# A change to a kernel

A Trainium2 kernel in raw Bass. Each change is traced through the code before it is run; then its result is given, and at the end why.

## The inputs

From the reference program:

~~~python
D_MODEL = 1024
BATCH = 1
SEQ = 2048
DEPTH = 1
CHUNK = 64
Q_BLOCK = 128
N_MEM = 256
EPS = 1e-6
ROPE_THETA = 500000.0
SB_HEADS = 8
SB_HEAD_DIM = D_MODEL // 16
SB_WIDTH = SB_HEADS * SB_HEAD_DIM
DF_HEADS = 4
DF_QK_DIM = D_MODEL // 32
DF_V_DIM = 2 * DF_QK_DIM
DF_WIDTH = DF_HEADS * DF_V_DIM
DF_ROT_DIMS = DF_QK_DIM // 4
MEM_HEADS = 4
MEM_HEAD_DIM = D_MODEL // 16
MEM_WIDTH = MEM_HEADS * MEM_HEAD_DIM
MIX_WIDTH = SB_WIDTH + DF_WIDTH + MEM_WIDTH
PROJ_SIZES = (SB_WIDTH, SB_WIDTH, SB_WIDTH, SB_WIDTH,
              2 * DF_HEADS * DF_QK_DIM, 2 * DF_HEADS * DF_QK_DIM,
              DF_WIDTH, DF_WIDTH,
              MEM_WIDTH, MEM_WIDTH)
PROJ_WIDTH = sum(PROJ_SIZES)
kernel_name = 'hymba_stickbreak_diffattn_memxattn_block'
_drawn_inputs = setup_inputs
def setup_inputs(seed: int = 0) -> dict:
    key = jax.random.key(seed)
    ks = jax.random.split(key, 12)
    f32 = jnp.float32
    x = jax.random.normal(ks[0], (BATCH, SEQ, D_MODEL), f32)
    mem = jax.random.normal(ks[1], (BATCH, N_MEM, D_MODEL), f32)
    offset = jax.random.randint(ks[2], (BATCH, 1), 0, 4096, dtype=jnp.int32)
    positions = (offset + jnp.arange(SEQ, dtype=jnp.int32)[None, :]).astype(jnp.int32)
    w_in = jax.random.normal(ks[3], (DEPTH, D_MODEL, PROJ_WIDTH), f32) * D_MODEL ** -0.5
    w_mem_kv = jax.random.normal(ks[4], (DEPTH, D_MODEL, 2 * MEM_WIDTH), f32) * D_MODEL ** -0.5
    w_out = jax.random.normal(ks[5], (DEPTH, MIX_WIDTH, D_MODEL), f32) * MIX_WIDTH ** -0.5
    g_pre = 1.0 + 0.02 * jax.random.normal(ks[6], (DEPTH, D_MODEL), f32)
    g_post = 1.0 + 0.02 * jax.random.normal(ks[7], (DEPTH, D_MODEL), f32)
    g_mem = 1.0 + 0.02 * jax.random.normal(ks[8], (DEPTH, D_MODEL), f32)
    g_subln = 1.0 + 0.02 * jax.random.normal(ks[9], (DEPTH, DF_V_DIM), f32)
    df_lambda = 0.1 * jax.random.normal(ks[10], (DEPTH, 4, DF_QK_DIM), f32)
    return {'x': x, 'mem': mem, 'positions': positions, 'w_in': w_in, 'w_mem_kv': w_mem_kv,
            'w_out': w_out, 'g_pre': g_pre, 'g_post': g_post, 'g_mem': g_mem,
            'g_subln': g_subln, 'df_lambda': df_lambda}
def setup_inputs(seed=0):
    import zlib
    import numpy as np
    out = dict(_drawn_inputs(seed))
    spreads = {}
    factors = {'g_post': 4.056, 'g_mem': 8.0, 'g_subln': 5.688, 'df_lambda': 4.744}
    for name, (base, spread) in spreads.items():
        noise = np.random.default_rng([zlib.crc32(name.encode()), seed]).standard_normal(out[name].shape)
        drawn = base * np.exp(spread * noise) if base else spread * noise
        out[name] = __import__('jax').numpy.asarray(drawn.astype(out[name].dtype))
    for name, factor in factors.items():
        out[name] = (out[name] * factor).astype(out[name].dtype)
    return out
~~~

## The kernel

This version passes the check below. Parts that the changes do not touch are left out, as marked.

~~~python
from contextlib import ExitStack
import math
import numpy as np
import concourse.bass as bass
from concourse import mybir
F32 = mybir.dt.float32
F32R = mybir.dt.float32r
BF16 = mybir.dt.bfloat16
I32 = mybir.dt.int32
ACT = mybir.ActivationFunctionType
ALU = mybir.AluOpType
AXX = mybir.AxisListType.X
P = 128
D = 1024
S = 2048
DC = D // P
SB = S // P
TQ = 512
NT = S // TQ
NMEM = 256
EPS = 1e-6
HD = 64
SB_H, DF_H, M_H = 8, 4, 4
DQ = 32
V_W = (SB_H + DF_H) * HD
WIDE, NARROW = 256, 128
# ... lines 27 to 34 left out
SB_STEPS = [(t, kb, max(0, kb - 4 * t)) for t in range(NT) for kb in range(4 * t + 4)]
N_ST = len(SB_STEPS)
SB_LAST = {t: max(i for i, s in enumerate(SB_STEPS) if s[0] == t) for t in range(NT)}
Z_BANK = (0, 1, 2, 3, 6)
# ... lines 39 to 42 left out
X_ITEMS = ([("m", 0, n) for n in range(NT)] + [("d", 0, n) for n in range(NT)] + [("m", 1, n) for n in range(NT)]
           + [("d", h, n) for h in (1, 2, 3) for n in range(NT)])
N_X = len(X_ITEMS) // NT
X_SLOT = (-1, -1, 1, 2, 4, 5, 7, 8, 11, 12, 13, 16, 18, 19, 20, 21, 23, 24, 25, 26, 28, 29, 30, 31)
X_AT = {s: [e for e in range(len(X_ITEMS)) if X_SLOT[e] == s] for s in range(-3, 40)}
X_D = [e for e, item in enumerate(X_ITEMS) if item[0] == "d"]
# ... lines 49 to 51 left out
N_SL = DF_H * SB // 2
UNITS = 6
GROUPS = (4, 4, 3, 3, 3)
GROUP_AT = tuple(sum(GROUPS[:g]) for g in range(len(GROUPS)))
N_GR = len(GROUPS)
PAIR = (SB + 1) * P
KEYS = 8 * P
# ... lines 59 to 61 left out
def df_units(s):
    h, big, small = df_pair(s)
    return ([(big, 0, 0, KEYS, m) for m in range(2)] + [(big, KEYS, KEYS, (big + 1) * P - KEYS, m) for m in range(2)]
            + [(small, (big + 1) * P, 0, (small + 1) * P, m) for m in range(2)])
def df_blocks(s, g):
    h, big, small = df_pair(s)
# ... lines 68 to 73 left out
def build(nc, x, mem, positions, w_wide, w_narrow, w_out, g_pre, g_post, g_mem, g_subln,
          df_lambda, const_sq, const_col, out):
    ctx = ExitStack()
    with ctx:
        def sb(name, shape, dt, stack=ctx):
            return stack.enter_context(nc.sbuf_tensor(name, shape, dt))
        def sem(name):
            return ctx.enter_context(nc.semaphore(name))
        def dram(name, shape):
            return nc.dram_tensor(name, shape, F32, kind="Internal").ap()
        v_scr = dram("v_scr", (SB_H + DF_H, S, HD))
        gate_scr = dram("gate_scr", (S, D))
        y_scr = dram("y_scr", (S, D))
        rot_scr = dram("rot_scr", (2, P, S))
        qk_scr = dram("qk_scr", (DF_H, 2, P, S))
        ident = sb("ident", [P, P], F32)
# ... lines 90 to 94 left out
        small = sb("small", [P, 256], F32)
        invf = small[:, 0:1]
        lam = small[:, 1:2]
        qk_scale = sb("qk_scale", [P, 1], F32)
        w_raw = sb("w_raw", [P, DC * WIDE], F32)
        with ExitStack() as a:
            p2 = sb("p2", [P, 2, PAIR], F32, a)
# ... lines 102 to 107 stand in the diff
        ring = sb("ring", [P, 6, TQ], F32)
        v1 = sb("v1", [P, SB, HD + 1], F32)
        acc = sb("acc", [P, 2, 4, HD], F32)
        ps = ctx.enter_context(nc.psum_tensor("ps", [P, 8, 512], F32))
        with ExitStack() as first:
            ht_hi = sb("ht_hi", [P, DC, S], F32R, first)
            ht_lo = sb("ht_lo", [P, DC, S], F32R, first)
# ... lines 115 to 119 left out
            with ExitStack() as a:
                ang = sb("ang", [P, S], F32, a)
                turns = sb("turns", [P, S], F32, a)
                red = sb("red", [P, S], F32, a)
                trig = sb("trig", [P, S], F32, a)
            with ExitStack() as a:
                sb_s = sb("sb_s", [P, S], F32R, a)
                sb_ma = sb("sb_ma", [P, S], F32R, a)
                sb_mb = sb("sb_mb", [P, S], F32R, a)
                sp_hi = sb("sp_hi", [P, 4, TQ], F32R, a)
# ... lines 130 to 139 left out
        with ExitStack() as last:
            wo_hi = sb("wo_hi", [P, DC, D], F32R, last)
            wo_lo = sb("wo_lo", [P, DC, D], F32R, last)
            with ExitStack() as a:
                df_q = sb("df_q", [P, 2, 2, S], F32R, a)
                df_k = sb("df_k", [P, 2, 2, S], F32R, a)
# ... lines 146 to 152 left out
            ob = sb("ob", [P, 2, D], F32, last)
            gpost_b = sb("gpost_b", [P, D], F32, last)
        mem_x, mem_h, mem_g = (ring[:, 2 * i:2 * i + 2, :].rearrange("p a b -> p (a b)") for i in range(3))
        gsub_b = small[:, 64:128]
        lam_in = small[:, 128:256]
        def w_hi(cols, dc):
            return w_hl[:, dc * cols:(dc + 1) * cols]
        def w_lo(cols, dc):
            return w_hl[:, (DC + dc) * cols:(DC + dc + 1) * cols]
        def raw(cols, dc):
            return w_raw[:, dc * cols:(dc + 1) * cols]
        spare = w_hl[:, 2 * DC * NARROW:].rearrange("p (a u n) -> p a u n", a=2, u=2)
# ... lines 165 to 170 stand in the diff
            return small[:, 128 + 32 * (s % 2) + k:128 + 32 * (s % 2) + k + n]
        def df_rc(b):
            return small[:, 192 + 4 * (b % 2):196 + 4 * (b % 2)]
        def df_tmp(k, n):
            return small[:, 200 + k:200 + k + n]
        cos_c = w_raw[:, DC * NARROW:DC * NARROW + TQ]
        sin_c = w_raw[:, DC * NARROW + TQ:DC * NARROW + 2 * TQ]
        def col(k, u, n=1):
            return small[:, 8 + 8 * k + 4 * u:8 + 8 * k + 4 * u + n]
        const_in, const_ok = sem("const_in"), sem("const_ok")
        x_in = [sem("x_in0"), sem("x_in1")]
        x_sq, x_var, x_ln, x_y0, x_nr, h_rows = (sem(n) for n in ("x_sq", "x_var", "x_ln", "x_y0", "x_nr", "h_rows"))
        ht_ps, ht_hi_ok, ht_lo_ok = sem("ht_ps"), sem("ht_hi_ok"), sem("ht_lo_ok")
        w_raw_in, w_hi_ok, w_lo_ok, w_free = sem("w_raw_in"), sem("w_hi_ok"), sem("w_lo_ok"), sem("w_free")
        vg_ps, vg_ok, vg_e, vg_ch = sem("vg_ps"), sem("vg_ok"), sem("vg_e"), sem("vg_ch")
        vg_out = [sem("vg_out0"), sem("vg_out1")]
        pos_in, trig_ch, trig_val, trig_out = sem("pos_in"), sem("trig_ch"), sem("trig_val"), sem("trig_out")
        sp_ps, sp_act, sp_dve = sem("sp_ps"), sem("sp_act"), sem("sp_dve")
        sb_z, sb_e, sb_ln, sb_sp, sb_hi, sb_lo, sb_cum, sb_w, sb_o, sb_acc, sb_ch = (
            sem("sb_" + n) for n in ("z", "e", "ln", "sp", "hi", "lo", "cum", "w", "o", "acc", "ch"))
        sb_zero = sem("sb_zero")
        sb_v, sb_yout = [sem("sb_v0"), sem("sb_v1")], [sem("sb_yout0"), sem("sb_yout1")]
        mm_in, mm_sq, mm_ch, mm_ln, mm_y0, mm_h, mm_ps, mm_hi, mm_lo, mm_kv, mm_ka, mm_kd = (
            sem("mm_" + n) for n in ("in", "sq", "ch", "ln", "y0", "h", "ps", "hi", "lo", "kv", "ka", "kd"))
        x_pj, m_qhi, m_qlo = sem("x_pj"), sem("m_qhi"), sem("m_qlo")
        m_s, m_mx, m_nm, m_p, m_t, m_pt, m_o, m_rc, m_y = (
            sem("m_" + n) for n in ("s", "mx", "nm", "p", "t", "pt", "o", "rc", "y"))
        m_yout = [sem("m_yout0"), sem("m_yout1")]
# ... lines 199 to 211 stand in the diff
        o_in, o_xr, o_out = ([sem(f"o_{n}{u}") for u in range(2)] for n in ("in", "xr", "out"))
        o_yg, o_tps, o_thi, o_tlo, o_ps, o_sq, o_ch, o_var, o_ln, o_y0, o_nr, o_n, o_fin = (
            sem("o_" + n) for n in ("yg", "tps", "thi", "tlo", "ps", "sq", "ch", "var", "ln", "y0", "nr", "n", "fin"))
        block = ctx.enter_context(nc.Block())
        y_rows = y_scr.rearrange("(t j p) n -> t p j n", j=4, p=P)
# ... lines 217 to 219 left out
        def _(sp):
# ... lines 221 to 223 left out
            sp.dma_start(small[:, 0:1], const_col).then_inc(const_in, 16)
            sp.dma_start(gpre_b[:], g_pre.broadcast_to((P, D))).then_inc(const_in, 16)
            sp.dma_start(gsub_b, g_subln.broadcast_to((P, HD))).then_inc(const_in, 16)
            sp.dma_start(lam_in, df_lambda.broadcast_to((P, 4 * DQ))).then_inc(const_in, 16)
# ... lines 228 to 288 left out
            sp.dma_start(mem_g, g_mem.broadcast_to((P, D))).then_inc(mm_in, 16)
# ... lines 290 to 295 left out
            def load_cos_sin(f):
# ... lines 297 to 299 left out
                n = X_ITEMS[X_D[f]][2]
                for q, dst in enumerate((cos_c, sin_c)):
                    sp.dma_start(dst, rot_scr[q, :, n * TQ:(n + 1) * TQ]).then_inc(df_cs, 16)
            def store_qk(f):
                _, h, n = X_ITEMS[X_D[f]]
                cols = slice(n * TQ, (n + 1) * TQ)
                sp.wait_ge(df_hi, f + 1)
                sp.dma_start(qk_scr[h, 0, :, cols], hi_tmp[:, f % 2, :].bitcast(F32)).then_inc(qk_out[f % 2], 16)
# ... lines 308 to 321 stand in the diff
            load_cos_sin(0)
            for slot in range(N_MT + 4):
                if slot - 1 in X_SPLIT and X_SPLIT[slot - 1] + 1 < N_X:
                    k = X_SPLIT[slot - 1] + 1
                    sp.wait_ge(w_lo_ok, (C_X + k) * DC)
                    sp.dma_start(w_raw_n, w_narrow[C_X + k - C_SB]).then_inc(w_raw_in, 16)
                i = slot - 3
                if 0 <= i < N_MT:
                    sp.wait_ge(m_y, i + 1)
# ... lines 331 to 333 left out
                for e in X_AT[slot - 2]:
                    if e in X_D:
                        f = X_D.index(e)
                        if f + 1 < len(X_D):
                            load_cos_sin(f + 1)
                        store_qk(f)
            for u in range(2):
# ... lines 341 to 348 stand in the diff
                if k >= 2:
                    sp.wait_ge(wo_lo_ok, k - 1)
                sp.dma_start(w_raw[:, (k % 2) * D:(k % 2 + 1) * D], w_out[k * P:(k + 1) * P, :]).then_inc(wo_in[k % 2], 16)
            for k in range(2):
                load_wo(k)
            for s in range(N_SL + 6):
                if s - 2 in WO_SLOT and WO_SLOT[s - 2] + 2 < DC:
                    load_wo(WO_SLOT[s - 2] + 2)
                if s >= 6 and s % 2 == 0:
                    b = (s - 6) // 2
                    sp.wait_ge(df_yok, b + 1)
                    for r4 in range(4):
                        h, *rows = df_pair(2 * b + r4 // 2)
                        qb = rows[r4 % 2]
                        sp.dma_start(y_scr[qb * P:(qb + 1) * P, (SB_H + h) * HD:(SB_H + h + 1) * HD],
                                     acc[:, b % 2, r4, :]).then_inc(df_yout[b % 2], 16)
                h = (s - 3) // 8 - 1
                if s >= 11 and s % 8 == 3 and h + 2 < DF_H:
                    sp.wait_ge(df_z, (h + 1) * 8 * UNITS)
                    load_qk(h + 2)
                    sp.wait_ge(df_o, (h + 1) * 8 * N_GR)
# ... lines 370 to 397 left out
        def _(pe):
            pe.wait_ge(const_ok, 6)
            def transposes(t, u, free):
                pe.wait_ge(h_rows, t + 1)
                for dc in range(DC):
                    if dc % 4 == 0 and free is not None:
                        pe.wait_ge(ht_lo_ok, free + (dc // 4 + 1))
                    mm = pe.transpose(ps[:, 2 * u + dc // 4, (dc % 4) * P:(dc % 4 + 1) * P],
# ... lines 406 to 413 left out
            with pe.Fori(0, N_V + N_G) as c:
                for b in range(8):
                    pe.wait_ge(vg_ok, c * 8 + (b + 1))
                    for r in range(2):
                        s = (2 * b + r) * P
                        dst = ps[:, b, r * WIDE:(r + 1) * WIDE]
                        for dc in range(DC):
# ... lines 421 to 424 left out
                            mm = pe.matmul(dst, ht_lo[:, dc, s:s + P], w_hi(WIDE, dc), start=False, stop=(dc == DC - 1))
# ... lines 426 to 428 left out
            def project(c, n, bank, done, part=None):
                for dc in range(DC) if part is None else range(2 * part, 2 * part + 2):
# ... lines 431 to 435 left out
                    mm = pe.matmul(ps[:, bank, :], w_lo(NARROW, dc), ht_hi[:, dc, cols], start=False, stop=(dc == DC - 1))
# ... lines 437 to 440 left out
            def sb_scores(h, i):
                t, kb, j0 = SB_STEPS[i % N_ST]
# ... lines 443 to 452 left out
                mm = pe.matmul(z, sb_s[:, kb * P:(kb + 1) * P], sb_mb[:, cols], start=False, stop=True)
                if diag:
                    mm = pe.matmul(ps[:, Z_BANK[i % 5], j0 * P:(j0 + 1) * P], ident_b[:], sb_mask[:], start=False, stop=True,
                                   skip_group_check=True)
                mm.then_inc(sb_z, 1)
            def sb_sums(h, i):
                j0 = SB_STEPS[i % N_ST][2]
                pe.wait_ge(sb_lo, h * N_ST + (i + 1))
                for part in (sp_hi, ring_r):
                    mm = pe.matmul(ps[:, Z_BANK[i % 5], j0 * P:TQ], negtri[:], part[:, i % 4, j0 * P:TQ], start=False, stop=True,
                                   skip_group_check=True)
                mm.then_inc(sb_cum, 1)
            def sb_values(h, i):
                t, kb, j0 = SB_STEPS[i % N_ST]
# ... lines 467 to 472 left out
                for j in range(j0, 4):
                    mm = pe.matmul(ps[:, 4 + i % 2, j * (HD + 1):(j + 1) * (HD + 1)], ring[:, 4 + i % 2, j * P:(j + 1) * P],
# ... lines 475 to 504 left out
            for b in range(2):
                pe.wait_ge(mm_h, b + 1)
                for dc in range(DC):
                    if dc % 4 == 0 and b == 1:
                        pe.wait_ge(mm_lo, dc // 4 + 1)
                    mm = pe.transpose(ps[:, dc // 4, (dc % 4) * P:(dc % 4 + 1) * P], mem_h[:, dc * P:(dc + 1) * P], ident[:])
                mm.then_inc(mm_ps, 1)
            pe.wait_ge(mm_lo, 4)
            for k in range(4):
# ... lines 514 to 516 left out
                for dc in range(DC):
                    pe.wait_ge(w_lo_ok, (C_MK + k) * DC + dc + 1)
                    for b in range(2 if k >= 2 else 1):
                        first, end = dc == 0, dc == DC - 1
                        if k < 2:
                            dst, rows = ps[:, 2 + k, 0:NMEM], slice(0, NMEM)
                            pe.matmul(dst, w_hi(NARROW, dc), mt_hi[:, dc, rows], start=first, stop=False)
                            pe.matmul(dst, w_hi(NARROW, dc), mt_lo[:, dc, rows], start=False, stop=False)
                            mm = pe.matmul(dst, w_lo(NARROW, dc), mt_hi[:, dc, rows], start=False, stop=end)
                        else:
                            dst, rows = ps[:, 2 * k + b, 0:P], slice(b * P, (b + 1) * P)
                            pe.matmul(dst, mt_hi[:, dc, rows], w_hi(NARROW, dc), start=first, stop=False)
                            pe.matmul(dst, mt_hi[:, dc, rows], w_lo(NARROW, dc), start=False, stop=False)
                            mm = pe.matmul(dst, mt_lo[:, dc, rows], w_hi(NARROW, dc), start=False, stop=end)
# ... lines 531 to 533 left out
            def x_project(e):
                kind, k, n = X_ITEMS[e]
                if e:
                    before = sum(x < e for x in X_D)
                    if e - 1 in X_D:
                        pe.wait_ge(df_t2, before)
                    else:
                        pe.wait_ge(m_qlo, e - before)
                project(C_X + e // NT, n, 7, x_pj)
            def x_exchange(f):
                pe.wait_ge(df_x, f + 1)
                pe.matmul(ps[:, 7, :], rotperm[:], ring[:, X_SRC, :], start=True, stop=True).then_inc(df_px, 1)
            pe.wait_ge(mm_ka, 4)
            for e in X_AT[-1]:
                x_project(e)
            for i in range(N_MT + 2):
                if i < N_MT:
                    p, qb = i // SB, i % SB
                    if qb % 4 == 0:
                        pe.wait_ge(m_qlo, i // 4 + 1)
                    pe.wait_ge(m_p, max(0, i - 1))
                    cols = slice(qb * P, (qb + 1) * P)
                    for a in range(2):
                        dst, half = ps[:, 2 * (i % 2) + a, 0:NMEM], slice(a * HD, (a + 1) * HD)
                        pe.matmul(dst, qm_hi[half, cols], km_hi[half, p, :], start=True, stop=False)
# ... lines 559 to 567 stand in the diff
                    pe.wait_ge(m_p, k + 1)
# ... lines 569 to 576 stand in the diff
                    pe.wait_ge(m_y, k)
                    pe.wait_ge(m_pt, k + 1)
                    for a in range(2):
                        for b in range(2):
                            mm = pe.matmul(ps[:, 6, a * HD:(a + 1) * HD],
# ... lines 582 to 593 stand in the diff
                    w = min(TQ, keys - g * TQ)
                    mm = pe.matmul(ps[:, 2 * (j % 3) + g, 0:w], df_q[0:3 * DQ, u, m, row * P:(row + 1) * P],
                                   df_k[0:3 * DQ, u, m, first + g * TQ:first + g * TQ + w], start=True, stop=True)
                if first + keys == (row + 1) * P:
                    mm = pe.matmul(ps[:, 2 * (j % 3) + g, w - P:w], ident_b[:], df_mask_qk[:], start=False, stop=True,
                                   skip_group_check=True)
                mm.then_inc(df_z, 1)
            def wait_evac(G):
                if G % N_GR in EVAC_ACT:
                    pe.wait_ge(df_at_a, evacs(G + 1, True))
                else:
                    pe.wait_ge(df_at_d, evacs(G + 1, False))
            def df_turn(s, g):
                G = s * N_GR + g
                first = GROUP_AT[g]
# ... lines 609 to 615 stand in the diff
                mm.then_inc(df_t, 1)
            def df_values(s, g):
                G = s * N_GR + g
                h = df_pair(s)[0]
                if g == 0 and s % 8 == 0:
                    pe.wait_ge(df_v[h % 2], 16 * (h // 2 + 1))
                if g == 0 and s % 2 == 0:
# ... lines 623 to 636 stand in the diff
                    if j < N_GR and 0 <= G < N_SL * N_GR:
                        df_values(G // N_GR, G % N_GR)
            def out_transposes(t, u, free):
                pe.wait_ge(o_yg, t + 1)
                for dc in range(DC):
                    if dc % 4 == 0 and free is not None:
                        pe.wait_ge(o_tlo, free + (dc // 4 + 1))
                    mm = pe.transpose(ps[:, 2 * u + dc // 4, (dc % 4) * P:(dc % 4 + 1) * P],
                                      yb[:, u, dc * P:(dc + 1) * P], ident[:])
                mm.then_inc(o_tps, 1)
            def out_products(t, u, free):
                pe.wait_ge(o_tlo, t * 2 + 2)
                for g in range(2):
                    if free is not None:
                        pe.wait_ge(o_n, free + (g + 1))
                    dst, cols = ps[:, 4 + 2 * u + g, :], slice(g * 512, (g + 1) * 512)
                    for dc in range(DC):
                        pe.matmul(dst, yt_hi[:, u, dc, :], wo_hi[:, dc, cols], start=(dc == 0), stop=False)
                        pe.matmul(dst, yt_hi[:, u, dc, :], wo_lo[:, dc, cols], start=False, stop=False)
                        mm = pe.matmul(dst, yt_lo[:, u, dc, :], wo_hi[:, dc, cols], start=False, stop=(dc == DC - 1))
                    mm.then_inc(o_ps, 1)
            pe.wait_ge(df_r, N_SL // 2)
# ... lines 659 to 672 left out
        def _(act):
# ... lines 674 to 760 left out
            def sb_stack_hi(h, n, k):
                cols = slice(n % NT * TQ, (n % NT + 1) * TQ)
                act.wait_ge(sp_ps, h * NT + (n + 1))
                dst, src, scale = ((sb_ma[0:HD, cols], ps[0:HD, 7, :], HD ** -0.5), (sb_s[HD:P, cols], ps[HD:P, 7, :], 1.0),
# ... lines 765 to 807 left out
            for k in range(4):
# ... lines 809 to 811 left out
                if k < 2:
                    nc.scalar.activation(km_hi[:, k, :], ps[:, 2 + k, 0:NMEM], ACT.Copy).then_inc(mm_ka, 1)
                else:
                    nc.scalar.activation(vm[:, :, (k - 2) * P:(k - 1) * P], ps[:, 2 * k:2 * k + 2, 0:P], ACT.Copy).then_inc(mm_ka, 1)
            def x_move(e):
                kind, k, n = X_ITEMS[e]
                act.wait_ge(x_pj, e + 1)
                if kind == "m":
                    if k:
                        act.wait_ge(m_s, 4 * n + 4)
                    nc.scalar.activation(qm_hi[:, n * TQ:(n + 1) * TQ], ps[:, 7, :], ACT.Copy, scale=HD ** -0.5).then_inc(m_qhi, 1)
                    return
                f = X_D.index(e)
# ... lines 825 to 828 left out
                nc.scalar.activation(ring[:, X_SRC, :], ps[:, 7, :], ACT.Copy, scale=qk_scale[:]).then_inc(df_x, 1)
            def x_hi(f):
                act.wait_ge(df_x2, f + 1)
                if f >= 2:
                    act.wait_ge(qk_out[f % 2], 32 * (f // 2))
                nc.scalar.activation(hi_tmp[:, f % 2, :], ring[:, X_SUM, :], ACT.Copy).then_inc(df_hi, 1)
# ... lines 835 to 856 stand in the diff
                    for dc in range(DC):
                        split_hi(C_X + X_SPLIT[i], NARROW, dc, (x_pj, NT * X_SPLIT[i]))
            def df_exp(s, j):
                row, at0, first, keys, m = df_units(s)[j]
                if s >= 3 and j == 0:
                    act.wait_ge(df_t, (s - 2) * N_GR)
# ... lines 863 to 865 left out
                dst = (p2 if m else p1)[:, s % (3 - m), at0:at0 + keys]
                bias, total = df_stat(s, (0, 2, 18)[j // 2] + m), df_stat(s, (10, 12, 22)[j // 2] + m)
                nc.scalar.activation(dst, df_ps(j)[:, 0:keys], ACT.Exp, bias=bias, scale=-1.0, accum_out=total).then_inc(df_e, 1)
            def df_rescale(s):
                act.wait_ge(df_ds, s + 1)
                nc.scalar.activation(df_stat(s, 8, 2), df_stat(s, 6, 2), ACT.Exp).then_inc(df_s0, 1)
            def df_weigh(s, part):
                h, big, small = df_pair(s)
                first, end = ((0, KEYS), (KEYS, (big + 1) * P), ((big + 1) * P, PAIR))[part]
                act.wait_ge(df_kap, s + 1)
                x = p2[:, s % 2, first:end]
                nc.scalar.activation(x, x, ACT.Copy, scale=df_stat(s, (28, 26, 27)[part])).then_inc(df_p2s, 1)
            def df_evac(s, g):
                G = s * N_GR + g
                w = GROUPS[g] * P
                act.wait_ge(df_t, G + 1)
                if G >= 3:
                    act.wait_ge(df_o, G - 2)
# ... lines 884 to 894 stand in the diff
            act.wait_ge(m_y, N_MT)
            for s in range(N_SL + 6):
# ... lines 897 to 912 stand in the diff
                    act.wait_ge(wo_in[k % 2], 16 * (k // 2 + 1))
                    nc.scalar.activation(wo_hi[:, k, :], w_raw[:, (k % 2) * D:(k % 2 + 1) * D], ACT.Copy).then_inc(wo_hi_ok, 1)
            def out_hi(t, u, free):
                act.wait_ge(o_tps, t + 1)
                if free is not None:
                    act.wait_ge(o_ps, free)
                for g in range(2):
                    nc.scalar.activation(yt_hi[:, u, 4 * g:4 * g + 4, :],
                                         ps[:, 2 * u + g, :].rearrange("p (c s) -> p c s", c=4), ACT.Copy).then_inc(o_thi, 1)
            def out_square(t, u, free):
                if free is not None:
                    act.wait_ge(o_out[u], free)
                    act.wait_ge(o_fin, t - 1)
                for g in range(2):
                    act.wait_ge(o_ps, t * 2 + (g + 1))
                    nc.scalar.activation(ob[:, u, g * 512:(g + 1) * 512], ps[:, 4 + 2 * u + g, :], ACT.Square,
                                         accum_out=col(g, u)).then_inc(o_sq, 1)
                rsqrt_of(col(2, u), col(3, u), col(4, u), o_var, t + 1, o_ln, o_y0)
# ... lines 931 to 943 left out
        def _(dve):
# ... lines 945 to 1051 left out
            def sb_add(h, i):
                t, kb, j0 = SB_STEPS[i]
# ... lines 1054 to 1114 left out
            def x_lo(e):
                _, k, n = X_ITEMS[e]
                g = k * NT + n
                cols = slice(n * TQ, (n + 1) * TQ)
                dve.wait_ge(m_qhi, g + 1)
                nc.vector.scalar_tensor_tensor(out=qm_lo[:, cols], in0=ps[:, 7, :], scalar=HD ** -0.5,
                                               in1=qm_hi[:, cols].bitcast(F32), op0=ALU.mult, op1=ALU.subtract).then_inc(m_qlo, 1)
            def x_cosine(f):
# ... lines 1123 to 1127 left out
                nc.vector.tensor_tensor(ring[:, X_SUM, :], ring[:, X_SRC, :], cos_c, ALU.mult).then_inc(df_t1, 1)
            def x_rotate(f):
                dve.wait_ge(df_px, f + 1)
                dve.wait_ge(df_t1, f + 1)
                nc.vector.tensor_tensor(ring[:, X_SRC, :], ps[:, 7, :], sin_c, ALU.mult).then_inc(df_t2, 1)
                dve.wait_ge(df_t2, f + 1)
                nc.vector.tensor_tensor(ring[:, X_SUM, :], ring[:, X_SUM, :], ring[:, X_SRC, :], ALU.add).then_inc(df_x2, 1)
            for e in X_AT[-1]:
                x_lo(e)
# ... lines 1137 to 1159 stand in the diff
                    else:
                        x_lo(e)
                if i in X_SPLIT:
                    for dc in range(DC):
                        split_lo(C_X + X_SPLIT[i], NARROW, dc)
            def df_min(s, j):
                row, _, first, keys, m = df_units(s)[j]
# ... lines 1167 to 1170 left out
                dst = df_stat(s, (0, 4, 18)[j // 2] + m)
                if j // 2 != 1:
                    nc.vector.tensor_reduce(dst, df_ps(j)[:, 0:keys], AXX, ALU.min).then_inc(df_mn, 1)
                    return
                nc.vector.tensor_reduce(dst, df_ps(j)[:, 0:keys], AXX, ALU.min).then_inc(df_b, 1)
                dve.wait_ge(df_b, 2 * s + m + 1)
                dve.wait_ge(df_mn, s * UNITS + j)
                nc.vector.tensor_tensor(df_stat(s, 2 + m), dst, df_stat(s, m), ALU.min).then_inc(df_mn, 1)
# ... lines 1179 to 1181 left out
            def df_stats(s):
                dve.wait_ge(df_e, (s + 1) * UNITS)
                dve.wait_ge(df_s0, s + 1)
                n = 5 * s
                nc.vector.tensor_tensor(df_stat(s, 14, 2), df_stat(s, 8, 2), df_stat(s, 10, 2), ALU.mult).then_inc(df_st, 1)
                dve.wait_ge(df_st, n + 1)
                nc.vector.tensor_tensor(df_stat(s, 20, 2), df_stat(s, 14, 2), df_stat(s, 12, 2), ALU.add).then_inc(df_st, 1)
                dve.wait_ge(df_st, n + 2)
                d = df_stat(s, 20, 4).rearrange("p (r m) -> p r m", r=2)
                if s % 2 == 0 and s >= 4:
                    dve.wait_ge(df_f, s // 2 - 1)
                nc.vector.reciprocal(df_stat(s, 16, 2), d[:, :, 1]).then_inc(df_st, 1)
                nc.vector.reciprocal(df_rc(s // 2)[:, 2 * (s % 2):2 * (s % 2) + 2], d[:, :, 0]).then_inc(df_st, 1)
                dve.wait_ge(df_st, n + 4)
                nc.vector.scalar_tensor_tensor(out=df_stat(s, 26, 2), in0=df_stat(s, 16, 2), scalar=lam, in1=d[:, :, 0],
                                               op0=ALU.mult, op1=ALU.mult).then_inc(df_st, 1)
                dve.wait_ge(df_st, n + 5)
                nc.vector.tensor_tensor(df_stat(s, 28), df_stat(s, 26), df_stat(s, 9), ALU.mult).then_inc(df_kap, 1)
            def df_evac(s, g):
                G = s * N_GR + g
                w = GROUPS[g] * P
                dve.wait_ge(df_t, G + 1)
# ... lines 1204 to 1209 stand in the diff
                nc.vector.tensor_reduce(ss, osq[:], AXX, ALU.add).then_inc(df_ss, 1)
                dve.wait_ge(df_st, 5 * (2 * b + 2))
                nc.vector.tensor_tensor(r2, df_rc(b), df_rc(b), ALU.mult).then_inc(df_g, 1)
                dve.wait_ge(df_ss, b + 1)
                dve.wait_ge(df_g, 2 * b + 1)
                nc.vector.tensor_tensor(ss, ss, r2, ALU.mult).then_inc(df_g, 1)
                dve.wait_ge(df_g, 2 * b + 2)
                nc.vector.tensor_scalar(var, ss, 1.0 / HD, EPS, ALU.mult, ALU.add).then_inc(df_var, 1)
            def df_norm(b):
                f = df_tmp(0, 4)
                dve.wait_ge(df_y0, b + 1)
                newton(df_tmp(4, 4), df_tmp(12, 4), df_tmp(16, 4), df_tmp(20, 4), df_nr, 4 * b)
                nc.vector.tensor_tensor(f, df_tmp(20, 4), df_rc(b), ALU.mult).then_inc(df_f, 1)
                dve.wait_ge(df_f, b + 1)
                if b >= 2:
                    dve.wait_ge(df_yout[b % 2], 64 * (b // 2))
                a = acc[:, b % 2]
                nc.vector.tensor_tensor(a, osb[:, b % 2], f.unsqueeze(2).broadcast_to((P, 4, HD)), ALU.mult).then_inc(df_r, 1)
                dve.wait_ge(df_r, b + 1)
                nc.vector.tensor_tensor(a, a, gsub_b.unsqueeze(1).broadcast_to((P, 4, HD)), ALU.mult).then_inc(df_yok, 1)
            for q in range(2):
                dve.wait_ge(m_yout[q], 16 * N_MT // 2)
            for s in range(N_SL + 6):
                for j in range(UNITS):
                    if s < N_SL:
                        df_min(s, j)
                    if j == 0 and 1 <= s <= N_SL:
# ... lines 1237 to 1247 stand in the diff
                    nc.vector.tensor_tensor(wo_lo[:, k, :], w_raw[:, (k % 2) * D:(k % 2 + 1) * D], wo_hi[:, k, :].bitcast(F32),
                                            ALU.subtract).then_inc(wo_lo_ok, 1)
            def out_gate(t, u, value):
                dve.wait_ge(o_in[u], value)
                nc.vector.tensor_tensor(yb[:, u, :], yb[:, u, :], gb[:, u, :], ALU.mult).then_inc(o_yg, 1)
# ... lines 1253 to 1257 left out
            def out_norm(t, u, value):
                dve.wait_ge(o_sq, t * 2 + 2)
                nc.vector.tensor_tensor(col(5, u), col(0, u), col(1, u), ALU.add).then_inc(o_ch, 1)
                dve.wait_ge(o_ch, t + 1)
                nc.vector.tensor_scalar(col(2, u), col(5, u), 1.0 / D, EPS, ALU.mult, ALU.add).then_inc(o_var, 1)
                dve.wait_ge(o_y0, t + 1)
                newton(col(2, u), col(4, u), col(5, u), small[:, 4 + u:5 + u], o_nr, t * 4)
                for g in range(2):
                    cols = slice(g * 512, (g + 1) * 512)
                    nc.vector.scalar_tensor_tensor(out=ob[:, u, cols], in0=ps[:, 4 + 2 * u + g, :], scalar=small[:, 4 + u:5 + u],
                                                   in1=gpost_b[:, cols], op0=ALU.mult, op1=ALU.mult).then_inc(o_n, 1)
# ... lines 1269 to 1290 left out
        def _(pool):
# ... lines 1292 to 1305 left out
            for s in range(N_SL):
                h, big, small = df_pair(s)
# ... lines 1308 to 1318 left out
def kernel(x, mem, positions, w_in, w_mem_kv, w_out, g_pre, g_post, g_mem, g_subln, df_lambda):
# ... lines 1320 to 1326 left out
    part, at = {}, 0
    for name, n in zip(names, sizes):
        part[name] = w[:, at:at + n]
# ... lines 1330 to 1369 left out
~~~

## The check

Each version is built for the chip and then run in the instruction-level simulator with its race detector on. The run must end, and the outputs must be finite and agree with the reference within bounds. A version can fail by a data race, a semaphore race, a deadlock, NaN or inf, wrong values, a read of memory that it has not written, or a refusal by the build. The simulator fills memory that was never written with NaN and refuses most reads of bytes that still belong to an earlier tile. The race detector takes semaphore waits and drains, with what follows from them, as order. Queue order serves between TensorE's matmuls and transposes, except in the row-tile case below; on another engine it does not order a compute instruction's write after an earlier compute instruction's read, whatever the distance. It also counts as data races, when nothing orders them, two engines on one PSUM bank and 32-partition quadrant, reads included; two matmuls from different row tiles of one tiling mode into one bank and quadrant; and two Pool instructions in which different Q7 cores both read or both write the same 16 partitions, the cores being counted from each operand's start partition. A wait on an engine's compute instruction covers its earlier compute instructions. Most reads of SBUF or PSUM bytes last written under another tensor's name are refused, padding included.

## Change 1, to the kernel above

~~~diff
--- before.py
+++ after.py
@@ -102,6 +102,7 @@
             at = sb("at", [P, 3, TQ], F32, a)
             osb = sb("osb", [P, 2, 4, HD], F32, a)
             osq = sb("osq", [P, 4, HD], F32, a)
+            ots = sb("ots", [HD, TQ], F32, a)
         w_hl = sb("w_hl", [P, 2 * DC * WIDE], F32R)
         with ExitStack() as a:
             ring_r = sb("ring_r", [P, 6, TQ], F32R, a)
@@ -165,6 +166,8 @@
         hi_tmp, lo_tmp = spare[:, 0], spare[:, 1]
         X_SUM, X_SRC = 4, 5
         psf = ps[:].rearrange("p b n -> p (b n)")
+        def m_col(k, i):
+            return small[:, 8 + 8 * k + 2 * (i % 4):10 + 8 * k + 2 * (i % 4)]
         def df_ps(j):
             return psf[:, (j % 3) * KEYS:(j % 3 + 1) * KEYS]
         def df_stat(s, k, n=1):
@@ -199,13 +202,14 @@
         df_cs, df_x, df_px, df_t1, df_t2, df_x2, df_hi, df_lo, df_scale = (
             sem("df_" + n) for n in ("cs", "x", "px", "t1", "t2", "x2", "hi", "lo", "scale"))
         qk_out = [sem("qk_out0"), sem("qk_out1")]
-        df_in, df_v, df_yout = ([sem(f"df_{n}{u}") for u in range(2)] for n in ("in", "v", "yout"))
+        df_v, df_yout = ([sem(f"df_{n}{u}") for u in range(2)] for n in ("v", "yout"))
+        df_in = [[sem(f"df_in{u}_{part}") for part in range(3)] for u in range(2)]
         df_z, df_mn, df_b, df_ds, df_e, df_s0, df_st, df_kap = (
             sem("df_" + n) for n in ("z", "mn", "b", "ds", "e", "s0", "st", "kap"))
         df_p1s, df_p2s, df_a, df_t, df_at_a, df_at_d, df_o = (
             sem("df_" + n) for n in ("p1s", "p2s", "a", "t", "at_a", "at_d", "o"))
-        df_oc, df_sq, df_ss, df_f, df_var, df_ln, df_y0, df_nr, df_r, df_g, df_yok = (
-            sem("df_" + n) for n in ("oc", "sq", "ss", "f", "var", "ln", "y0", "nr", "r", "g", "yok"))
+        df_oc, df_ot, df_ob, df_sq, df_ss, df_f, df_var, df_ln, df_y0, df_nr, df_r, df_g, df_yok = (
+            sem("df_" + n) for n in ("oc", "ot", "ob", "sq", "ss", "f", "var", "ln", "y0", "nr", "r", "g", "yok"))
         pool_go = sem("pool_go")
         lam_ch, lam_e = sem("lam_ch"), sem("lam_e")
         wo_in, wo_hi_ok, wo_lo_ok, gpost_in = [sem("wo_in0"), sem("wo_in1")], sem("wo_hi_ok"), sem("wo_lo_ok"), sem("gpost_in")
@@ -308,14 +312,13 @@
                 sp.wait_ge(df_lo, f + 1)
                 sp.dma_start(qk_scr[h, 1, :, cols], lo_tmp[:, f % 2, :].bitcast(F32)).then_inc(qk_out[f % 2], 16)
             def load_qk(h):
-                u = h % 2
-                for n in range(NT):
-                    cols = slice(n * TQ, (n + 1) * TQ)
-                    for dst, row, parts in ((df_k, 2 * DQ, (0, 1, 0)), (df_q, 0, (0, 0, 1))):
-                        for r, part in enumerate(parts):
-                            sp.dma_start(dst[r * DQ:(r + 1) * DQ, u, :, cols].bitcast(F32),
-                                         qk_scr[h, part, row:row + 2 * DQ, cols].rearrange("(m p) s -> p m s", m=2)
-                                         ).then_inc(df_in[u], 16)
+                u, half = h % 2, S // 2
+                for part, dst, row, first in ((0, df_k, 2 * DQ, 0), (0, df_q, 0, half), (1, df_k, 2 * DQ, half), (2, df_q, 0, 0)):
+                    cols = slice(first, first + half)
+                    for r, hl in enumerate((0, 1, 0) if dst is df_k else (0, 0, 1)):
+                        sp.dma_start(dst[r * DQ:(r + 1) * DQ, u, :, cols].bitcast(F32),
+                                     qk_scr[h, hl, row:row + 2 * DQ, cols].rearrange("(m p) s -> p m s", m=2)
+                                     ).then_inc(df_in[u][part], 16)
             def load_df_v(h):
                 dst = v2[:] if h % 2 else v1[:, :, 0:HD]
                 sp.dma_start(dst, v_rows[h + SB_H]).then_inc(df_v[h % 2], 16)
@@ -341,8 +344,8 @@
                 sp.wait_ge(qk_out[u], 32 * len(X_D) // 2)
             sp.wait_ge(x_pj, len(X_ITEMS))
             sp.wait_ge(m_y, N_MT)
+            load_qk(0)
             load_df_v(0)
-            load_qk(0)
             load_df_v(1)
             load_qk(1)
             def load_wo(k):
@@ -559,9 +562,6 @@
                         pe.matmul(dst, qm_hi[half, cols], km_lo[half, p, :], start=False, stop=False)
                         mm = pe.matmul(dst, qm_lo[half, cols], km_hi[half, p, :], start=False, stop=True)
                     mm.then_inc(m_s, 1)
-                for e in X_AT[i - 1]:
-                    if e in X_D:
-                        x_exchange(X_D.index(e))
                 if 1 <= i <= N_MT:
                     k = i - 1
                     pe.wait_ge(m_pt, max(0, k - 1))
@@ -569,8 +569,6 @@
                     for ab in range(4):
                         mm = pe.transpose(ps[:, 4 + k % 2, ab * P:(ab + 1) * P], ring[:, k % 2, ab * P:(ab + 1) * P], ident[:])
                     mm.then_inc(m_t, 1)
-                for e in X_AT[i]:
-                    x_project(e)
                 if i >= 2:
                     k = i - 2
                     p = k // SB
@@ -582,12 +580,17 @@
                                            ring[:, 2 + k % 2, (2 * a + b) * P:(2 * a + b + 1) * P],
                                            vm[:, b, (2 * p + a) * HD:(2 * p + a + 1) * HD], start=(b == 0), stop=(b == 1))
                     mm.then_inc(m_o, 1)
+                for e in X_AT[i - 1]:
+                    if e in X_D:
+                        x_exchange(X_D.index(e))
+                for e in X_AT[i]:
+                    x_project(e)
             def df_scores(s, j):
                 row, _, first, keys, m = df_units(s)[j]
                 u = df_pair(s)[0] % 2
                 U = s * UNITS + j
-                if j == 0 and s % 8 == 0:
-                    pe.wait_ge(df_in[u], 16 * 6 * NT * (s // 16 + 1))
+                if s % 8 == 0 and j % 2 == 0:
+                    pe.wait_ge(df_in[u][j // 2], (96, 48, 48)[j // 2] * (s // 16 + 1))
                 if U >= 3:
                     pe.wait_ge(df_e, U - 2)
                 for g in range(-(-keys // TQ)):
@@ -609,7 +612,9 @@
                 big = df_pair(s)[1] + 1
                 end = first + GROUPS[g]
                 pe.wait_ge(df_a, 3 * s + (1 if end <= 8 else 2 if end <= big else 3))
-                if G:
+                if g == 0 and s >= 3 and s % 2:
+                    pe.wait_ge(df_ob, (s - 1) // 2)
+                elif G:
                     wait_evac(G - 1)
                 for n in range(GROUPS[g]):
                     mm = pe.transpose(ps[:, 6, n * P:(n + 1) * P], p1[:, s % 3, (first + n) * P:(first + n + 1) * P], ident[:])
@@ -623,14 +628,22 @@
                     pe.wait_ge(df_oc, s // 2)
                 wait_evac(G)
                 for n, (r, row, kb) in enumerate(df_blocks(s, g)):
-                    o0 = (2 * (s % 2) + r) * HD
+                    o0 = (2 * (s % 2) + r) * P
                     v = v2[:, kb, :] if h % 2 else v1[:, kb, 0:HD]
-                    mm = pe.matmul(ps[:, 7, o0:o0 + HD], at[:, G % 3, n * P:(n + 1) * P], v, start=(kb == 0), stop=(kb == row))
+                    mm = pe.matmul(ps[0:HD, 7, o0:o0 + P], v, at[:, G % 3, n * P:(n + 1) * P], start=(kb == 0), stop=(kb == row))
                 mm.then_inc(df_o, 1)
-            for s in range(N_SL + 3):
+            def df_turn_back(b):
+                pe.wait_ge(df_oc, b + 1)
+                wait_evac((2 * b + 3) * N_GR - 1 if 2 * b + 3 <= N_SL else N_SL * N_GR - 1)
+                for r4 in range(4):
+                    mm = pe.transpose(ps[:, 6, r4 * HD:(r4 + 1) * HD], ots[:, r4 * P:(r4 + 1) * P], ident[0:HD, 0:HD])
+                mm.then_inc(df_ot, 1)
+            for s in range(N_SL + 4):
                 for j in range(UNITS):
                     if s < N_SL:
                         df_scores(s, j)
+                    if j == 5 and s >= 4 and s % 2 == 0:
+                        df_turn_back(s // 2 - 2)
                     if j < N_GR and 2 <= s < N_SL + 2:
                         df_turn(s - 2, j)
                     G = (s - 2) * N_GR + j - 1
@@ -835,22 +848,22 @@
             for e in X_AT[-1]:
                 x_move(e)
             for i in range(N_MT + 3):
-                for e in X_AT[i - 1] if i else []:
-                    if e in X_D:
-                        x_hi(X_D.index(e))
                 if i < N_MT:
                     act.wait_ge(m_nm, i + 1)
                     act.wait_ge(m_t, max(0, i - 1))
-                    act.wait_ge(m_y, max(0, i - 1))
+                    act.wait_ge(m_y, max(0, i - 3))
                     for a in range(2):
                         e = nc.scalar.activation(ring[:, i % 2, a * NMEM:(a + 1) * NMEM], ps[:, 2 * (i % 2) + a, 0:NMEM],
-                                                 ACT.Exp, bias=col(1, i % 2, 2)[:, a:a + 1], accum_out=col(2, i % 2, 2)[:, a:a + 1])
+                                                 ACT.Exp, bias=m_col(1, i)[:, a:a + 1], accum_out=m_col(2, i)[:, a:a + 1])
                     e.then_inc(m_p, 1)
                 if 1 <= i <= N_MT:
                     k = i - 1
                     act.wait_ge(m_t, k + 1)
                     act.wait_ge(m_o, max(0, k - 1))
                     nc.scalar.activation(ring[:, 2 + k % 2, :], ps[:, 4 + k % 2, :], ACT.Copy).then_inc(m_pt, 1)
+                for e in X_AT[i - 1] if i else []:
+                    if e in X_D:
+                        x_hi(X_D.index(e))
                 for e in X_AT[i]:
                     x_move(e)
                 if i in X_SPLIT:
@@ -884,11 +897,11 @@
                 nc.scalar.activation(at[:, G % 3, 0:w], ps[:, 6, 0:w], ACT.Copy).then_inc(df_at_a, 1)
             def df_take(b):
                 act.wait_ge(df_o, 2 * N_GR * (b + 1))
-                if b >= 2:
-                    act.wait_ge(df_r, b - 1)
-                nc.scalar.activation(osb[:, b % 2], ps[:, 7, 0:4 * HD].rearrange("p (j d) -> p j d", j=4), ACT.Copy).then_inc(df_oc, 1)
+                if b:
+                    act.wait_ge(df_ot, b)
+                nc.scalar.activation(ots[:], ps[0:HD, 7, :], ACT.Copy).then_inc(df_oc, 1)
             def df_square(b):
-                act.wait_ge(df_oc, b + 1)
+                act.wait_ge(df_ob, b + 1)
                 if b:
                     act.wait_ge(df_ss, b)
                 nc.scalar.activation(osq[:], osb[:, b % 2], ACT.Square).then_inc(df_sq, 1)
@@ -897,16 +910,16 @@
                 for j in range(UNITS):
                     if s < N_SL:
                         df_exp(s, j)
-                    if j < 2 and s >= 4 and s % 2 == 0 and s < N_SL + 4:
-                        (df_take, df_square)[j](s // 2 - 2)
+                    if j == 0 and 4 <= s < N_SL + 4 + s % 2:
+                        (df_square if s % 2 else df_take)((s - s % 2) // 2 - 2)
                     if j == 3 and s < N_SL:
                         df_rescale(s)
                     if j in (0, 1, 3) and 1 <= s <= N_SL:
                         df_weigh(s - 1, (0, 1, None, 2)[j])
                     if j in EVAC_ACT and 2 <= s < N_SL + 2:
                         df_evac(s - 2, j)
-                    if j == 3 and s >= 4 and s % 2 == 0 and s < N_SL + 4:
-                        b = s // 2 - 2
+                    if j == 3 and s >= 5 and s % 2 and s < N_SL + 5:
+                        b = (s - 5) // 2
                         rsqrt_of(df_tmp(4, 4), df_tmp(8, 4), df_tmp(12, 4), df_var, b + 1, df_ln, df_y0)
                 if s in WO_SLOT:
                     k = WO_SLOT[s]
@@ -1137,23 +1150,23 @@
             for i in range(N_MT + 3):
                 if i < N_MT:
                     dve.wait_ge(m_s, i + 1)
-                    nc.vector.tensor_reduce(col(0, i % 2, 2), ps[:, 2 * (i % 2):2 * (i % 2) + 2, 0:NMEM], AXX, ALU.max).then_inc(m_mx, 1)
+                    nc.vector.tensor_reduce(m_col(0, i), ps[:, 2 * (i % 2):2 * (i % 2) + 2, 0:NMEM], AXX, ALU.max).then_inc(m_mx, 1)
                     dve.wait_ge(m_mx, i + 1)
-                    dve.wait_ge(m_p, max(0, i - 1))
-                    nc.vector.tensor_scalar(col(1, i % 2, 2), col(0, i % 2, 2), -1.0, None, ALU.mult).then_inc(m_nm, 1)
-                for e in X_AT[i - 1] if i else []:
-                    if e in X_D:
-                        x_rotate(X_D.index(e))
+                    dve.wait_ge(m_p, max(0, i - 3))
+                    nc.vector.tensor_scalar(m_col(1, i), m_col(0, i), -1.0, None, ALU.mult).then_inc(m_nm, 1)
                 if 2 <= i < N_MT + 2:
                     k = i - 2
                     dve.wait_ge(m_o, k + 1)
                     if k >= 2:
                         dve.wait_ge(m_yout[k % 2], 16 * (k // 2))
-                    nc.vector.reciprocal(col(3, k % 2, 2), col(2, k % 2, 2)).then_inc(m_rc, 1)
+                    nc.vector.reciprocal(m_col(3, k), m_col(2, k)).then_inc(m_rc, 1)
                     dve.wait_ge(m_rc, k + 1)
                     nc.vector.tensor_tensor(acc[:, k % 2, 0:2, :],
                                             ps[:, 6, 0:2 * HD].rearrange("p (a d) -> p a d", a=2),
-                                            col(3, k % 2, 2).unsqueeze(2).broadcast_to((P, 2, HD)), ALU.mult).then_inc(m_y, 1)
+                                            m_col(3, k).unsqueeze(2).broadcast_to((P, 2, HD)), ALU.mult).then_inc(m_y, 1)
+                for e in X_AT[i - 1] if i else []:
+                    if e in X_D:
+                        x_rotate(X_D.index(e))
                 for e in X_AT[i]:
                     if e in X_D:
                         x_cosine(X_D.index(e))
@@ -1204,6 +1217,11 @@
                 if G >= 3:
                     dve.wait_ge(df_o, G - 2)
                 nc.vector.tensor_copy(at[:, G % 3, 0:w], ps[:, 6, 0:w]).then_inc(df_at_d, 1)
+            def df_rows(b):
+                dve.wait_ge(df_ot, b + 1)
+                if b >= 2:
+                    dve.wait_ge(df_sq, b - 1)
+                nc.vector.tensor_copy(osb[:, b % 2], ps[:, 6, 0:4 * HD].rearrange("p (j d) -> p j d", j=4)).then_inc(df_ob, 1)
             def df_variance(b):
                 ss, var, r2 = df_tmp(0, 4), df_tmp(4, 4), df_tmp(16, 4)
                 dve.wait_ge(df_sq, b + 1)
@@ -1237,11 +1255,13 @@
                         df_stats(s - 1)
                     if j < N_GR and j not in EVAC_ACT and 2 <= s < N_SL + 2:
                         df_evac(s - 2, j)
-                    if s >= 4 and s % 2 == 0 and s < N_SL + 4:
+                    if 4 <= s < N_SL + 4 and s % 2 == 0 and j == 5:
+                        df_rows(s // 2 - 2)
+                    if 5 <= s < N_SL + 5 and s % 2:
                         if j == 2:
-                            df_variance(s // 2 - 2)
+                            df_variance((s - 5) // 2)
                         if j == 5:
-                            df_norm(s // 2 - 2)
+                            df_norm((s - 5) // 2)
                 if s - 1 in WO_SLOT:
                     k = WO_SLOT[s - 1]
                     dve.wait_ge(wo_hi_ok, k + 1)
~~~

### Trace

1. The hunks in order.
- `ots` [64, 512] F32, 2048 bytes per partition, after `osq`.
- `m_col(k, i)`: columns of `small`, four deep.
- Semaphores: `df_in` becomes 2x3; `df_ot` and `df_ob` are new.
- `load_qk`: 12 DMAs in three parts. `load_qk(0)` goes before `load_df_v(0)`.
- PE memory loop: exchange and project move behind the value products (bank 7 against banks 4 to 6).
- `df_scores`: part waits. `df_turn`: waits `df_ob` at some g=0. `df_values`: output transposed, `ps[0:HD, 7, ...]`. `df_turn_back` writes bank 6. Loop bound is N_SL + 4.
- ACT: `x_hi` moved, `m_y` wait relaxed, `df_take` writes `ots`, `df_square` and the rsqrt go one slot later.
- DVE: `m_col`, `x_rotate` moved, `df_rows` added, `df_variance` and `df_norm` go to odd slots.

2. Space and aliasing of `ots`. p2 17408 + at 6144 + osb 2048 + osq 1024 + ots 2048 = 28672 bytes. The later tensors at the same base are w_hl 16384 + ring 12288 = 28672. So `ots` lies over ring slot 5 (X_SRC) and ends where ring ends. Its first write, `df_take(0)`, waits `df_o` 10, far behind the last `x_rotate`. Who writes `ots` before PE reads it? `activation(ots[:], ps[0:HD, 7, :])` writes all 64 x 512, and the transposes read those same bytes.

3. `m_col`. Columns run from 8 + 8k to 15 + 8k, so k = 0..3 stays in 8..39. Trip i=4 rewrites the slot of i=0. `m_col(1, 4)` waits `m_p` 1, which is exp 0. The accumulator `m_col(2, 4)` waits `m_y` 1, which is behind reciprocal 0. `m_col(0, 4)` follows `m_s` 5, and PE's scores 4 waited `m_p` 3, whose exp waited `m_nm` 3; that covers the read at i=0. `m_col(3, 4)` follows `m_o` 5, whose PE waited `m_y` 4. All are ordered.

4. Could the memory-loop moves form a cycle? Take slot 5, with e=4 (f=0) at slot 4 and e=5 at slot 5. PE: scores 5, transposes 4, values 3, exchange 0 (needs `df_x` 1 from ACT slot 4), then project 5, which waits `df_t2` 1. DVE slot 5: max 5, y of k=3 after `m_o` 4, then `x_rotate(0)` after `df_px` 1. PE issued both before project 5. ACT slot 5 needs `m_nm` 6, `m_t` 5 and then `df_x2` 1. SP slot 6 waits `m_y` 4, issued in DVE slot 5. The printed waits have no cycle; the rest of `x_cosine` and `load_cos_sin` is left out.

5. `load_qk` counts. Part 0 gets 6 DMAs = 96, parts 1 and 2 get 48 each, matching `(96, 48, 48)`. Units 0 and 1 read the big row (second half of q) against keys 0..1023, which is part 0. Units 2 and 3 read keys from 1024, part 1. Units 4 and 5 read the small row, part 2. The reload for h + 2 sits behind `df_z`, so each old wait has been met. Nothing is wrong here.

6. `df_values`. lhsT = v [128, 64], rhs = at [128, 128], out [64, 128] at offset (2(s%2)+r)*128, at most 512 columns: one bank. `start` at kb=0 clears bits only of finished groups. `df_take(b)` waits `df_o` 10(b+1). The values of the next even s wait `df_oc` b+1 before overwriting.

7. `df_turn_back(b)`, PE slot s=2b+4, j=5. For b=0 it waits `df_oc` 1 and evac G=14, the last turn issued (slice 2, g=4). `df_turn(3, 0)` then waits `df_ob` 1. For b=15, s=34, it waits evac 159. Bank 6 is ordered. The transpose has K=64, rows 0..63 only, so no second row tile of that mode enters bank 6. `df_rows(b)` rewrites `osb[b%2]` after `df_sq` b-1, and DVE itself waited `df_r` b-1 inside `df_norm(b-2)`.

8. The delayed DVE stages. `df_variance` and `df_norm` now run under `if 5 <= s < N_SL + 5 and s % 2`, at j=2 and j=5, for b=(s-5)//2. They read `df_rc(b)`, a two-deep buffer. Who rewrites it, and when? `df_stats(s - 1)` is issued under `if j == 0 and 1 <= s <= N_SL`. In DVE slot 5, j=0, that is `df_stats(4)`, writing `df_rc(2)`, the same columns as `df_rc(0)`.

The guard for that write is `if s % 2 == 0 and s >= 4: dve.wait_ge(df_f, s // 2 - 1)`, with s=4: `df_f` >= 1. The only printed increment of `df_f` is in `df_norm`: `nc.vector.tensor_tensor(f, df_tmp(20, 4), df_rc(b), ALU.mult).then_inc(df_f, 1)`.

By hand:
- Slot 4 (even): before the change it called `df_norm(0)` at j=5 and set `df_f` to 1. After it, slot 4, j=5 calls `df_rows(0)` and not `df_norm(0)`.
- Slot 5, j=0: `df_min(5, 0)`, then `df_stats(4)`; two operations later DVE waits for `df_f` >= 1, and the value is 0.
- Slot 5, j=5: `df_norm(0)` would make it 1, but it stands later in the same DVE stream.

The Trainium skill's PSUM page has the VectorE queue as strict FIFO, so `df_norm(0)` cannot pass the wait. No other engine raises `df_f`.

9. What happens around it? DVE stops before the reciprocals of slice 4, so `df_kap` never reaches 5. ACT's `df_weigh(4, 0)` waits for that in slot 5. ACT's square in slot 5 is issued earlier and changes nothing. PE soon lacks minima and exponentials. No schedule avoids it: the wait precedes its sole increment on one engine.

10. Weighing. The memory-loop reordering, the `df_in` parts, the transposed values, bank 6 and the `ots` alias show no race in printed lines. The stages moved by one slot cross the `df_f` guard in `df_stats(4)`, a certain self-wait on DVE at slot 5. The forecast is a deadlock, before any output of this phase is complete.

Verdict before the run: it deadlocks (chance of passing: 3 in 100).

### Result

The version deadlocked.

~~~text
DeadlockException: Deadlock detected!
simulate(): machine quiescent with 39 timeline(s) still parked — deadlock:
  core 0 I-12266: parked on SemWait { wait: SyncWait { sync_type: semaphore, id: 213, ant_name: Some("df_f"), wait_mode: sem_ge_imm, wait_value: Some(1), wait_reg: None }, receive_overhead_ns: 7 }
  core 0 I-14354: parked on SemWait { wait: SyncWait { sync_type: semaphore, id: 202, ant_name: Some("df_p2s"), wait_mode: sem_ge_imm, wait_value: Some(13), wait_reg: None }, receive_overhead_ns: 8 }
  core 0 I-4478: parked on SemWait { wait: SyncWait { sync_type: semaphore, id: 205, ant_name: Some("df_at_a"), wait_mode: sem_ge_imm, wait_value: Some(10), wait_reg: None }, receive_overhead_ns: 29 }
[cut]
~~~

## Trying a fix

Step 8 found this: `df_f` at least 1 is the guard in `df_stats(4)`, and `df_p2s` 13 is the unreached `df_weigh(4, 0)`. The message is cut. `df_rc` needs a third slot, with the guard one pair back, so the delayed `df_norm` stays.

~~~diff
--- before.py
+++ after.py
@@ -174,5 +174,5 @@
             return small[:, 128 + 32 * (s % 2) + k:128 + 32 * (s % 2) + k + n]
         def df_rc(b):
-            return small[:, 192 + 4 * (b % 2):196 + 4 * (b % 2)]
+            return small[:, 224 + 4 * (b % 3):228 + 4 * (b % 3)]
         def df_tmp(k, n):
             return small[:, 200 + k:200 + k + n]
@@ -1202,6 +1202,6 @@
                 dve.wait_ge(df_st, n + 2)
                 d = df_stat(s, 20, 4).rearrange("p (r m) -> p r m", r=2)
-                if s % 2 == 0 and s >= 4:
-                    dve.wait_ge(df_f, s // 2 - 1)
+                if s % 2 == 0 and s >= 6:
+                    dve.wait_ge(df_f, s // 2 - 2)
                 nc.vector.reciprocal(df_stat(s, 16, 2), d[:, :, 1]).then_inc(df_st, 1)
                 nc.vector.reciprocal(df_rc(s // 2)[:, 2 * (s % 2):2 * (s % 2) + 2], d[:, :, 0]).then_inc(df_st, 1)
~~~

`df_stats(6)`, in slot 7, is the first to reuse a slot and waits for `df_f` 1, which `df_norm(0)` raises in slot 5. Columns 224 to 235 lie past the last printed `df_tmp` column, 223, and inside `small`; `lam_in` used them early. A left-out use of those columns, or a second fault in the transposed values that the deadlock hid, remains possible. The printed waits of the later slots show no cycle. Chance of passing: 85 in 100.

The patched version passed the check.

The pass confirms that three slots, with the guard one pair back, close the fault while `df_norm` keeps its odd slots; the patched version was not run on a chip. The patch cures the fault and gives up only space: `df_rc` now takes twelve columns of `small` instead of eight. The two hunks were not run apart. By the code each needs the other: with three slots alone, the wait for `df_f` 1 stays in slot 5, and with the later guard alone, `df_stats(4)` writes over `df_rc(0)` before `df_variance(0)` reads it.

## Why change 1 failed

A wait for a count is met only if its increment does not stand later in the same engine's stream. That follows from the code together with the Trainium skill's PSUM page, which calls the VectorE queue strict FIFO. Before the change, `df_norm(0)` ran in slot 4, ahead of the guard in slot 5. A chip would hang too (not run).

The trace in hindsight. Step 8 decided it, by walking slot 5 and comparing the `df_f` guard with the place of its only printed increment. Step 5's row halves and step 6's "clears bits only of finished groups" rest on `df_pair` and `df_blocks`, whose bodies are left out in whole or in part; step 4 said that the rest of `x_cosine` and `load_cos_sin` is left out. The pass of the patched version, which keeps the rest of the change, settles for the simulator the doubts about `ots`, bank 6, the `df_in` parts and the memory-loop order. The trace named no second fault, and the run showed none. Step 9 has PE lacking "minima and exponentials", but PE has no printed wait for minima. The printed code waits for `df_at_a` only on PE, in `wait_evac`, so the parked `df_at_a` 10 puts PE on an evacuation by ACT.

To carry over. When a stage is moved to a later slot of a software pipeline, find each semaphore it increments and check every wait on it that now stands before the stage in the same engine's stream, or on another engine whose later work the stage needs. Where the move carries an increment past such a guard, and the buffer's depth requires that guard, one cure is to change the buffer's depth and the guard's offset together; another can be to move the guarded write later too.
